# A change to a kernel

A Trainium2 kernel in Tile for eight cores. Each change is traced through the code before it is run; then its result is given, and at the end why.

## The inputs

From the reference program:

~~~python
D_MODEL = 1024
BATCH = 1
SEQ = 1024
DEPTH = 1
CHUNK = 64
HEAD_DIM = 64
SB_HEADS = 8
SB_WIDTH = SB_HEADS * HEAD_DIM
SW_Q_HEADS = 8
SW_KV_HEADS = 2
SW_GROUP = SW_Q_HEADS // SW_KV_HEADS
SW_WIDTH = SW_Q_HEADS * HEAD_DIM
SW_KV_WIDTH = SW_KV_HEADS * HEAD_DIM
WINDOW = 128
WINDOW_CHUNKS = WINDOW // CHUNK
Q_BLOCK = 128
N_BRANCH = 2
IN_WIDTH = 3 * SB_WIDTH + SW_WIDTH + 2 * SW_KV_WIDTH + N_BRANCH * D_MODEL
IN_SPLITS = (SB_WIDTH, 2 * SB_WIDTH, 3 * SB_WIDTH,
             3 * SB_WIDTH + SW_WIDTH,
             3 * SB_WIDTH + SW_WIDTH + SW_KV_WIDTH,
             3 * SB_WIDTH + SW_WIDTH + 2 * SW_KV_WIDTH,
             3 * SB_WIDTH + SW_WIDTH + 2 * SW_KV_WIDTH + D_MODEL)
PEER_HEADS = 8
PEER_NKEYS = 128
PEER_EXPERTS = PEER_NKEYS * PEER_NKEYS
PEER_QDIM = 256
PEER_HALF = PEER_QDIM // 2
PEER_TOPK = 16
PEER_BLOCK = 128
RMS_EPS = 1e-6
kernel_name = 'hybrid_sb_swa_peer_adaln_block'
_drawn_inputs = setup_float32
def setup_float32(seed: int = 0) -> dict:
    key = jax.random.key(0)
    ks = jax.random.split(key, 16)
    f32 = jnp.float32
    d = D_MODEL
    return {
        'x': jax.random.normal(ks[0], (BATCH, SEQ, d), f32),
        'c': jax.random.normal(ks[1], (BATCH, d), f32),
        'w_ada': jax.random.normal(ks[2], (DEPTH, d, 6 * d), f32) * d ** -0.5,
        'b_ada': jax.random.normal(ks[3], (DEPTH, 6 * d), f32) * 0.01,
        'norm1_g': 1.0 + 0.02 * jax.random.normal(ks[4], (DEPTH, d), f32),
        'w_in': jax.random.normal(ks[5], (DEPTH, d, IN_WIDTH), f32) * d ** -0.5,
        'sb_proj': jax.random.normal(ks[6], (DEPTH, SB_WIDTH, d), f32) * SB_WIDTH ** -0.5,
        'sw_proj': jax.random.normal(ks[7], (DEPTH, SW_WIDTH, d), f32) * SW_WIDTH ** -0.5,
        'sw_sinks': jax.random.normal(ks[8], (DEPTH, SW_Q_HEADS), f32),
        'w_out': jax.random.normal(ks[9], (DEPTH, d, d), f32) * d ** -0.5,
        'norm2_g': 1.0 + 0.02 * jax.random.normal(ks[10], (DEPTH, d), f32),
        'peer_wq': jax.random.normal(ks[11], (DEPTH, d, PEER_HEADS * PEER_QDIM), f32) * d ** -0.5,
        'peer_sub_keys': jax.random.normal(ks[12], (DEPTH, PEER_HEADS, 2, PEER_NKEYS, PEER_HALF), f32) * PEER_HALF ** -0.5,
        'peer_u': jax.random.normal(ks[13], (DEPTH, PEER_EXPERTS, d), f32) * d ** -0.5,
        'peer_v': jax.random.normal(ks[14], (DEPTH, PEER_EXPERTS, d), f32) * PEER_HEADS ** -0.5,
        'final_g': 1.0 + 0.02 * jax.random.normal(ks[15], (d,), f32),
    }
def setup_float32(seed=0):
    import zlib
    import numpy as np
    out = dict(_drawn_inputs(seed))
    spreads = {}
    factors = {'b_ada': 3.125,
     'norm1_g': 3.929,
     'sw_sinks': 187.392,
     'norm2_g': 10.487,
     'final_g': 22.541}
    for name, (base, spread) in spreads.items():
        noise = np.random.default_rng([zlib.crc32(name.encode()), seed]).standard_normal(out[name].shape)
        drawn = base * np.exp(spread * noise) if base else spread * noise
        out[name] = jnp.asarray(drawn.astype(out[name].dtype))
    for name, factor in factors.items():
        out[name] = (out[name] * factor).astype(out[name].dtype)
    return out
def setup_inputs():
    return {k: jnp.asarray(v).astype(jnp.bfloat16) for k, v in setup_float32(0).items()}
~~~

## The kernel

This version passes the check below. Parts that the changes do not touch are left out, as marked.

~~~python
from concourse import mybir
import concourse.bass as bass
BF = mybir.dt.bfloat16
H = mybir.dt.float16
F = mybir.dt.float32
FR = mybir.dt.float32r
I32 = mybir.dt.int32
A = mybir.ActivationFunctionType
O = mybir.AluOpType
X = mybir.AxisListType.X
GROUPS = [list(range(8))]
NEG = -1.0e6
# ... lines 13 to 22 left out
def kernel(tc, ins, outs):
    with tc.sbuf_pool(name="sb", bufs=1) as P, tc.psum_pool(name="ps", bufs=1) as PS:
        body(tc, ins, outs, P, PS)
def body(tc, ins, outs, P, PS, dbg=None, stop=None):
# ... lines 27 to 29 left out
    def T(shape, dt, kb, name):
        uid[0] += 1
        return P.tile(shape, dt, name=f"{name}_{uid[0]}", tag=f"{name}_{uid[0]}", offset=int(kb * KB))
    def PA(name, dt=F):
        return PS.tile([128, 1024], dt, name=name, tag="A", bufs=2)
    def PB(name, dt=F):
        return PS.tile([128, 512 if dt == F else 1024], dt, name=name, tag="B", bufs=2)
    def P1(name, tag, dt=F):
        return PS.tile([128, 512 if dt == F else 1024], dt, name=name, tag=tag, bufs=1)
# ... lines 39 to 43 left out
    ident = T([128, 128], BF, 168, "ident")
    identh = T([128, 128], H, 168.25, "identh")
    identf = T([128, 128], F, 168.5, "identf")
    sbmask = T([128, 128], BF, 169, "sbmask")
    swbias = T([128, 256], BF, 169.25, "swbias")
    iota_b = T([128, 128], BF, 169.75, "iota_b")
    modT = T([128, 8, 6], F, 170, "modT")
    smallv = T([128, 128], F, 170.25, "smallv")
    fg_b = T([128, 1024], BF, 170.75, "fg_b")
    g1_b = T([128, 1024], F, 172.75, "g1_b")
    E16 = T([16, 2, 8, 128], FR, 176.75, "E16")
    x1 = T([128, 1024], F, 184.75, "x1")
    xown = T([128, 1024], BF, 188.75, "xown")
# ... lines 57 to 61 left out
    cvec = T([128, 8], BF, 166, "cvec")
    bada = T([1, 768], BF, 0, "bada")
    gb16 = T([8, 2, 128], BF, 1.5, "gb16")
    sink1 = T([128, 1], BF, 167.75, "sink1")
    wada = T([128, 8, 768], BF, 96, "wada")
    xb = T([128, 8, 1024], BF, 80, "xb")
    wb = T([128, 8, 640], BF, 128, "wb")
    wf = T([128, 8, 640], H, 138, "wf")
    nc.sync.dma_start(out=cvec[:], in_=ins["c"][0].rearrange("(p k) -> p k", k=8))
    nc.sync.dma_start(out=bada[:], in_=ins["b_ada"][:, :])
    xv = ins["x"][0].rearrange("(a p) d -> p a d", p=128)
    wv = ins["w_ada"][0].rearrange("(p k) n -> p k n", k=8)
    for q in range(2):
        nc.sync.dma_start(out=wada[:, 4 * q:4 * q + 4, :], in_=wv[:, 4 * q:4 * q + 4, :])
    nc.sync.dma_start(out=gb16[:, 0, :], in_=ins["norm1_g"][0].rearrange("(k p) -> k p", p=128))
    nc.sync.dma_start(out=gb16[:, 1, :], in_=ins["norm2_g"][0].rearrange("(k p) -> k p", p=128))
    nc.sync.dma_start(out=sink1[:], in_=ins["sw_sinks"][0:1, 0:1].to_broadcast([128, 1]))
    for q in range(4):
        nc.sync.dma_start(out=xb[:, 2 * q:2 * q + 2, :], in_=xv[:, 2 * q:2 * q + 2, :])
    onesf = T([128, 128], F, 4, "onesf")
    zc = T([128, 128], F, 4.5, "zc")
    mf = T([128, 128], F, 5, "mf")
    iot = T([128, 128], F, 5.5, "iot")
    d0 = T([128, 256], F, 6, "d0")
    d1 = T([128, 256], F, 7, "d1")
    slopes = T([128, 8], F, 2.25, "slopes")
    slope = T([128, 1], F, 2.5, "slope")
    nhalf, phalf = smallv[:, 112:120], smallv[:, 120:128]
    g.memset(nhalf, -0.5)
    g.memset(phalf, 0.5)
    g.memset(onesf[:], 1.0)
    g.affine_select(identf[:], onesf[:], pattern=[[-1, 128]], compare_op=O.is_equal, fill=0.0, base=0, channel_multiplier=1)
    v.tensor_copy(ident[:], identf[:])
    v.tensor_copy(identh[:], identf[:])
    g.memset(zc[:], 0.0)
    g.affine_select(mf[:], zc[:], pattern=[[-1, 128]], compare_op=O.is_gt, fill=NEG, base=0, channel_multiplier=1)
    v.tensor_copy(sbmask[:], mf[:])
    g.iota(iot[:], pattern=[[1, 128]], base=0, channel_multiplier=0, allow_small_or_imprecise_dtypes=True)
    v.tensor_copy(iota_b[:], iot[:])
    for w in range(2):
        v.tensor_copy(E16[:, w, :, :], identf[0:16, 8 * w:8 * w + 8].unsqueeze(2).to_broadcast([16, 8, 128]))
    for h in range(8):
        g.memset(slopes[:, h:h + 1], -8.0 * 2.0 ** (-(h + 1)))
    nc.sync.dma_start(out=slope[:], in_=slopes[:, bass.ds(pid, 1)])
    g.iota(nidx[:], pattern=[[1, 128]], base=0, channel_multiplier=0)
    off = 0
    for a in range(8):
        n = 16 // (a + 1)
        g.iota(payl[:, off:off + n], pattern=[[1, n]], base=16 * a, channel_multiplier=0)
        off += n
    g.iota(payl[:, 42:50], pattern=[[16, 8]], base=128, channel_multiplier=0)
    with tc.high_priority(offset=-300):
        g.iota(d0[:], pattern=[[-1, 256]], base=128, channel_multiplier=1, allow_small_or_imprecise_dtypes=True)
        v.tensor_scalar(d1[:], d0[:], -1.0, None, op0=O.mult)
        v.tensor_tensor(d0[:], d0[:], d1[:], O.max)
        v.tensor_scalar(d0[:], d0[:], slope[:, 0:1], None, op0=O.mult)
        v.memset(d0[0:64, 0:64], NEG)
        v.memset(d0[0:64, 192:256], NEG)
        v.memset(d0[64:128, 0:128], NEG)
        v.tensor_copy(swbias[:], d0[:])
    csf = T([128, 8], F, 166.25, "csf")
    csh = T([128, 8], H, 166.5, "csh")
    one1 = T([1, 1], H, 166.75, "one1")
    mymod = T([128, 6], F, 167, "mymod")
    s.activation(csf[:], cvec[:], A.Silu)
    v.tensor_copy(csh[:], csf[:])
    v.memset(one1[:], 1.0)
    ps_m = PB("ps_m")
    for j in range(6):
        for k in range(8):
            pe.matmul(ps_m[:, j:j + 1], wada[:, k, j * 128:(j + 1) * 128], csh[:, k:k + 1], start=(k == 0), stop=False)
        pe.matmul(ps_m[:, j:j + 1], bada[0:1, j * 128:(j + 1) * 128], one1[:], start=False, stop=True)
    v.tensor_copy(mymod[:], ps_m[:, 0:6])
    exchange(modT[:], mymod[:], repeat="R p j -> S p R j")
    mod = modT[:].rearrange("p r j -> p (r j)")
    wi = ins["w_in"][0].rearrange("(k p) n -> p k n", p=128)
    v.tensor_copy(wb[0:1, 0, 0:1], mymod[0:1, 0:1])
    for c0, n, src in ((0, 64, pid * 64 + 1536), (64, 64, pid * 64), (128, 64, kvh * 64 + 2048), (192, 64, pid * 64 + 512),
                       (256, 64, pid * 64 + 1024), (320, 64, kvh * 64 + 2176), (384, 128, pid * 128 + 2304), (512, 128, pid * 128 + 3328)):
        nc.sync.dma_start(out=wb[:, :, c0:c0 + n], in_=wi[:, :, bass.ds(src, n)])
    urs = []
    uv = ins["peer_u"][0].rearrange("(a p) d -> p a d", p=128)
    for q in range(4):
# ... lines 145 to 150 stand in the diff
    for i in range(2):
        pe.transpose(ps_g[:, i * 8:i * 8 + 8], gb16[0:8, i, :], ident[0:8, 0:8])
    v.tensor_copy(gvec[:].rearrange("p a k -> p (a k)"), ps_g[:, 0:16])
    a1, a2 = smallv[:, 32:40], smallv[:, 40:48]
    v.scalar_tensor_tensor(a1, mod[:, 8:16], 1.0, gvec[:, 0, :], O.add, O.mult)
    v.scalar_tensor_tensor(a2, mod[:, 32:40], 1.0, gvec[:, 1, :], O.add, O.mult)
    xT = T([128, 8, 1024], BF, 112, "xT")
    jk = T([128, 1024], BF, 8, "jk")
    jk2 = T([128, 1024], BF, 10, "jk2")
    ssc = smallv[:, 0:8]
    cs16 = smallv[:, 8:24]
    rstd_c, std_c = smallv[:, 8:16], smallv[:, 16:24]
    for a in range(8):
        if a % 4 == 3:
            v.scalar_tensor_tensor(jk2[:], xb[:, a, :], 1.0, xb[:, a, :], O.mult, O.mult, accum_out=ssc[:, a:a + 1])
        else:
            s.activation(jk[:], xb[:, a, :], A.Square, accum_out=ssc[:, a:a + 1])
    for a in range(8):
        pt = P1("pt", "CD"[a % 2], BF)
        for k in range(8):
# ... lines 171 to 239 stand in the diff
        for n in range((W + 511) // 512):
            c0, c1 = n * 512, min(W, n * 512 + 512)
            pe.matmul(z[:, c0:c1], qT[:, j * 128:(j + 1) * 128], kT[1][:, c0:c1], start=True, stop=True, skip_group_check=True)
            if c1 == W:
                pe.matmul(z[:, W - 128:W], ident[:], sbmask[:], start=False, stop=True, skip_group_check=True)
        return z, W
    sinkc = smallv[:, 48:49]
    v.tensor_copy(sinkc, sink1[:])
    mx, nm, den, es = smallv[:, 56:64], smallv[:, 64:72], smallv[:, 72:80], smallv[:, 80:88]
    pw = T([128, 8, 256], H, 0, "pw")
    pT = T([128, 8, 256], H, 4, "pT")
# ... lines 251 to 258 stand in the diff
        off = 8 * KB + 512 * sum(range(j + 2, 9))
        z, W = zmm(j)
        Ls[j] = T([128, W], F, off / KB, "L")
        s.activation(Ls[j][:], z[:, 0:W], A.Softplus, scale=0.125)
    def scan(j):
        L = Ls[j]
        v.tensor_tensor_scan(L[:, ::-1], L[:, ::-1], L[:, ::-1], 0.0, O.add, O.max)
    def second(j):
        zs[j] = zmm(j)
    def weights(j):
# ... lines 269 to 275 stand in the diff
        for k in range(8):
            pe.matmul(pv[:, 0:128], xT[:, k, a * 128:(a + 1) * 128], wf[:, k, 256:384], start=(k == 0), stop=False)
        pe.matmul(pv[:, 0:128], std_r[:, a * 128:(a + 1) * 128], bias2[:, 256:384], start=False, stop=True)
        s.activation(vt[:, a, :], pv[:, 0:128], A.Copy, scale=rstd_c[:, a:a + 1])
    def window(q):
        scw = P1("scw", "CD"[q % 2])
        sv = scw[:].rearrange("p (a n) -> p a n", n=256)
        scs[q] = sv
        for b in range(2):
            a = 2 * q + b
            qb = qT[:, a * 128:(a + 1) * 128]
            if a == 0:
                pe.matmul(sv[:, b, 0:128], qb, kT[0][:, 0:128], start=True, stop=True, skip_group_check=True)
                pe.matmul(sv[:, b, 128:256], qb, kT[0][:, 0:128], start=False, stop=True, skip_group_check=True)
            else:
                pe.matmul(sv[:, b, :], qb, kT[0][:, (a - 1) * 128:(a + 1) * 128], start=(b == 0), stop=True, skip_group_check=True)
            pe.matmul(sv[:, b, :], ident[:], swbias[:], start=False, stop=True, skip_group_check=True)
    def wmax(q):
        sv = scs[q]
        if q == 0:
            v.memset(sv[:, 0, 0:128], 8 * NEG)
        hs = slice(2 * q, 2 * q + 2)
        v.tensor_reduce(mx[:, hs], sv[:, :, :], X, O.max)
        v.tensor_scalar(mx[:, hs], mx[:, hs], 0.125, sinkc, op0=O.mult, op1=O.max)
        v.tensor_scalar(nm[:, hs], mx[:, hs], -1.0, None, op0=O.mult)
    def wexp(q):
        for b in range(2):
            a = 2 * q + b
            s.activation(pw[:, a, :], scs[q][:, b, :], A.Exp, bias=nm[:, a:a + 1], scale=0.125, accum_out=den[:, a:a + 1])
    def wnorm(hf):
        hs = slice(hf * 4, hf * 4 + 4)
        s.activation(es[:, hs], nm[:, hs], A.Exp, bias=sinkc, scale=1.0)
# ... lines 308 to 314 stand in the diff
            pe.transpose(pt2[:, b * 128:(b + 1) * 128], pw[:, hf * 4 + b // 2, (b % 2) * 128:(b % 2 + 1) * 128], identh[:])
        v.tensor_copy(pT[:, hf * 4:hf * 4 + 4, :].rearrange("p a n -> p (a n)"), pt2[:])
    def turn(j):
        W = 128 * (j + 1)
# ... lines 319 to 326 stand in the diff
            pe.matmul(py[0:64, (j % 4) * 128:(j % 4 + 1) * 128], vt[:, i, 0:64], atT[:, i * 128:(i + 1) * 128], start=(i == 0), stop=(i == j))
    def outs_sw(hf, py):
        for a in range(hf * 4, hf * 4 + 4):
            o = py[64:128, (a % 4) * 128:(a % 4 + 1) * 128]
            if a > 0:
                pe.matmul(o, vt[:, a - 1, 64:128], pT[:, a, 0:128], start=True, stop=False)
            pe.matmul(o, vt[:, a, 64:128], pT[:, a, 128:256], start=(a == 0), stop=True)
# ... lines 334 to 345 stand in the diff
        for k in range(8):
            pe.transpose(pu[:, k * 128:(k + 1) * 128], urs[i // 4][:, i % 4, k * 128:(k + 1) * 128], ident[:])
        dst = UT[:, i, :, :].rearrange("p k e -> p (k e)")
        if i % 2 == 0:
# ... lines 350 to 368 stand in the diff
        window(2)
        values(4)
        first(2)
        wmax(3)
        wmax(2)
        values(3)
        first(1)
# ... lines 376 to 381 stand in the diff
        scan(1)
# ... lines 383 to 458 stand in the diff
        psm = [PA("psA"), PA("psB")]
        for n in range(2):
            r4 = slice(n * 4, n * 4 + 4)
            for i, mm in ((0, m1), (1, m2)):
                for r in range(4 * n, 4 * n + 4):
                    for q in range(4):
                        pe.matmul(psm[i][:, r * 128:(r + 1) * 128], projs[i][:, q, r * 128:(r + 1) * 128], ys[:, i, q, :], start=(q == 0), stop=(q == 3))
                v.scalar_tensor_tensor(mm[:, r4, :], gr[:, r4, i, :], 1.0, psm[i][:, n * 512:(n + 1) * 512].rearrange("p (r t) -> p r t", r=4), O.add, O.mult)
            v.tensor_tensor(mT[:, r4, :], m1[:, r4, :], m2[:, r4, :], O.add)
        ss2 = smallv[:, 88:92]
        xn2 = T([128, 1024], H, 18, "xn2")
        for n in range(2):
            cs = slice(n * 512, (n + 1) * 512)
            pso = PB("pso")
            for k in range(8):
                pe.matmul(pso[:], mT[:, k, :], wo[:, k, cs], start=(k == 0), stop=(k == 7))
# ... lines 475 to 481 stand in the diff
        g.tensor_tensor(ss2[:, 2:3], ss2[:, 2:3], smallv[:, 112:113], O.pow)
        for n in range(2):
            cs = slice(n * 512, (n + 1) * 512)
            v.tensor_scalar(xn2[:, cs], x1[:, cs], ss2[:, 2:3], None, op0=O.mult)
            ph = PB("ph", H)
            for k in range(4):
                kk = n * 4 + k
                pe.transpose(ph[:, k * 128:(k + 1) * 128], xn2[:, kk * 128:(kk + 1) * 128], identh[:])
                src = ph[:, k * 128:(k + 1) * 128]
                if k % 2 == 0:
                    v.tensor_scalar(h2h[:, kk, :], src, a2[:, kk:kk + 1], mod[:, 24 + kk:25 + kk], op0=O.mult, op1=O.add)
                else:
# ... lines 494 to 501 stand in the diff
        return
    qf = T([128, 16, 128], FR, 4, "qf")
    sc = T([128, 16, 128], F, 12, "sc")
    sci = sc[:].bitcast(I32)
    sc2 = T([128, 16, 128], F, 20, "sc2")
    tv = T([128, 8, 2, 16], F, 28, "tv")
    tvf = tv[:].rearrange("p h q a -> p (h q) a")
    for q in range(4):
        pq = PB("pq")
        for i in range(4):
            hp = q * 4 + i
            for k in range(8):
                pe.matmul(pq[:, i * 128:(i + 1) * 128], wqs[hp // 8][:, k, (hp % 8) * 128:(hp % 8 + 1) * 128], h2h[:, k, :], start=(k == 0), stop=(k == 7))
        s.copy(qf[:, q * 4:q * 4 + 4, :].rearrange("p a b -> p (a b)"), pq[:])
        psc = PB("psc")
        for i in range(4):
            hp = q * 4 + i
            pe.matmul(psc[:, i * 128:(i + 1) * 128], qf[:, hp, :], keyT[:, hp, :], start=True, stop=True)
        v.scalar_tensor_tensor(
            sci[:, q * 4:q * 4 + 4, :], psc[:].bitcast(I32).rearrange("p (a b) -> p a b", a=4), -128,
            nidx[:].unsqueeze(1).to_broadcast([128, 4, 128]), O.bitwise_and, O.bitwise_or)
        for hp in range(q * 4, q * 4 + 4):
            v.max(tvf[:, hp, 0:8], sc[:, hp, :])
            v.match_replace(sc2[:, hp, :], tvf[:, hp, 0:8], sc[:, hp, :], -1e30)
            v.max(tvf[:, hp, 8:16], sc2[:, hp, :])
    ii = T([128, 256], I32, 29, "ii")
    idxf = T([128, 8, 2, 16], F, 30, "idxf")
    v.tensor_single_scalar(ii[:], tv[:].bitcast(I32).rearrange("p h q a -> p (h q a)"), 127, O.bitwise_and)
    v.tensor_copy(idxf[:].rearrange("p h q a -> p (h q a)"), ii[:])
    cand = T([128, 8, 50], F, 4, "cand")
    cand2 = T([128, 8, 50], F, 5.75, "cand2")
    off = 0
    for a in range(8):
        n = 16 // (a + 1)
        v.tensor_tensor(cand[:, :, off:off + n], tv[:, :, 0, a:a + 1].to_broadcast([128, 8, n]), tv[:, :, 1, 0:n], O.add)
        off += n
    v.tensor_tensor(cand[:, :, 42:50], tv[:, :, 0, 8:16], tv[:, :, 1, 0:1].to_broadcast([128, 8, 8]), O.add)
    candi = cand[:].bitcast(I32)
    v.scalar_tensor_tensor(candi, candi, -256, payl[:].unsqueeze(1).to_broadcast([128, 8, 50]), O.bitwise_and, O.bitwise_or)
    bv = T([128, 8, 16], F, 7.5, "bv")
    for h in range(8):
        v.max(bv[:, h, 0:8], cand[:, h, :])
        v.match_replace(cand2[:, h, :], bv[:, h, 0:8], cand[:, h, :], -1e30)
        v.max(bv[:, h, 8:16], cand2[:, h, :])
    ex = T([128, 8, 16], F, 8, "ex")
    gd = smallv[:, 96:104]
    v.tensor_tensor(ex[:], bv[:], bv[:, :, 0:1].to_broadcast([128, 8, 16]), O.subtract)
    s.activation(ex[:], ex[:], A.Exp)
    v.tensor_reduce(gd, ex[:], X, O.add)
    v.reciprocal(gd, gd)
    ijg = T([128, 3, 128], F, 10.5, "ijg")
    v.tensor_tensor(ijg[:, 2, :].rearrange("p (h k) -> p h k", h=8), ex[:], gd.unsqueeze(2).to_broadcast([128, 8, 16]), O.mult)
    bi = T([128, 2, 128], I32, 8.5, "bi")
    rk = T([128, 2, 128], F, 9.5, "rk")
    bvi = bv[:].bitcast(I32).rearrange("p h k -> p (h k)")
    v.tensor_single_scalar(bi[:, 0, :], bvi, 0xF0, O.bitwise_and)
    v.tensor_single_scalar(bi[:, 1, :], bvi, 0x0F, O.bitwise_and)
    v.tensor_copy(rk[:], bi[:])
    sel = T([128, 16, 128], BF, 12, "sel")
    for w in range(2):
        rv = rk[:, w, :].rearrange("p (h k) -> p h k", h=8)
        for a in range(16):
            v.scalar_tensor_tensor(
                sel[:, a, :].rearrange("p (h k) -> p h k", h=8), rv, float(16 * a if w == 0 else a),
                idxf[:, :, w, a:a + 1].to_broadcast([128, 8, 16]), O.is_equal, O.mult)
        v.tensor_tensor(sel[:, 0:8, :], sel[:, 0:8, :], sel[:, 8:16, :], O.add)
        v.tensor_tensor(sel[:, 0:4, :], sel[:, 0:4, :], sel[:, 4:8, :], O.add)
        v.tensor_tensor(sel[:, 0:2, :], sel[:, 0:2, :], sel[:, 2:4, :], O.add)
        v.tensor_tensor(ijg[:, w, :], sel[:, 0, :], sel[:, 1, :], O.add)
    ijgT = T([128, 3, 128], F, 166, "ijgT")
    pij = PB("pij")
    for w in range(3):
        pe.transpose(pij[:, w * 128:(w + 1) * 128], ijg[:, w, :], identf[:])
    v.tensor_copy(ijgT[:].rearrange("p a b -> p (a b)"), pij[:, 0:384])
    Vs = [T([128, 8, 1024], BF, 64, "V"), T([128, 8, 1024], BF, 96, "V")]
    vv = ins["peer_v"][0].rearrange("(a p) d -> p a d", p=128)
    for q in range(4):
        nc.sync.dma_start(out=Vs[q // 2][:, (q % 2) * 4:(q % 2) * 4 + 4, :], in_=vv[:, q * 4:q * 4 + 4, :])
    gS = [T([128, 16, 512], H, 112, "gS"), T([128, 16, 512], H, 80, "gS")]
    grecv = [T([128, 8, 16, 64], H, 144, "grecv"), T([128, 8, 16, 64], H, 128, "grecv")]
    for hf in range(2):
        gsend = T([128, 8, 16, 64], H, 16 * hf, "gsend")
        gsv = gsend[:].rearrange("p s i t -> p (s i) t")
        for tg in range(16):
            oa = T([128, 4, 128], H, 160 + 1 * (tg % 3), "oa")
            ob = T([128, 4, 128], H, 163 + 1 * (tg % 3), "ob")
            for u in range(4):
                t = hf * 64 + tg * 4 + u
                v.tensor_scalar(oa[:, u, :], iota_b[:], ijgT[:, 0, t:t + 1], ijgT[:, 2, t:t + 1], op0=O.is_equal, op1=O.mult)
                (g if u % 2 else v).tensor_scalar(ob[:, u, :], iota_b[:], ijgT[:, 1, t:t + 1], None, op0=O.is_equal)
            pg = PB("pg1")
# ... lines 593 to 595 left out
            s.copy(dst, pg[:].rearrange("p (t n) -> p t n", t=4))
        if hf == 0:
            exchange(grecv[0][:], gsend[:], rearrange="R p S i t -> S p R i t")
    for hf in range(2):
        for e in range(0, 16, 2):
            pS = PA("pS")
# ... lines 602 to 608 left out
    def weigh(hf):
        for e in range(16):
            w = gS[hf][:, e, :].rearrange("p (r t) -> p r t", r=8)
            v.tensor_tensor(w, w, grecv[hf][:, :, e, :], O.mult)
    x2s = [T([128, 1024], F, 160, "x2")] * 2
    ofs = [T([128, 1024], BF, 164, "of")] * 2
    xgs = [T([128, 1024], F, 32, "xg")] * 2
    s3 = smallv[:, 104:112]
    oalls = [T([128, 8, 1024], BF, 40, "oall")] * 2
    def produce(hf, gq):
        ysend = T([128, 8, 2, 64], H, 8 * hf + 2 * gq, "ysend")
        yr = T([128, 8, 2, 64], H, 16 + 8 * hf + 2 * gq, "yr")
        for b in range(2):
            dt = 2 * gq + b
            pV = P1("pV", "CD"[b])
# ... lines 624 to 627 left out
            if b == 0:
                v.tensor_scalar(dst, src, mod[:, 40 + dt:41 + dt], None, op0=O.mult)
            else:
                s.activation(dst, src, A.Copy, scale=mod[:, 40 + dt:41 + dt])
        exchange(yr[:], ysend[:], rearrange="R p S k t -> S p R k t")
        return yr
    def consume(hf, gq, yr):
        hs = slice(hf * 64, hf * 64 + 64)
        cs = slice(gq * 256, (gq + 1) * 256)
        x2, of, xg, oall = x2s[hf], ofs[hf], xgs[hf], oalls[hf]
        for w in (4, 2, 1):
            v.tensor_tensor(yr[:, 0:w], yr[:, 0:w], yr[:, w:2 * w], O.add)
        po = PB("po", H)
        for b in range(2):
            pe.transpose(po[hs, b * 128:(b + 1) * 128], yr[:, 0, b, :], identh[:])
        v.tensor_tensor(x2[hs, cs], po[hs, 0:256], x1[hs, cs], O.add)
        s.activation(of[hs, cs], x2[hs, cs], A.Square, scale=1.0 / 32.0, accum_out=s3[hs, gq:gq + 1])
        v.tensor_tensor(xg[hs, cs], x2[hs, cs], fg_b[hs, cs], O.mult)
        if gq == 3:
            v.tensor_reduce(s3[hs, 4:5], s3[hs, 0:4], X, O.add)
            v.tensor_scalar(s3[hs, 4:5], s3[hs, 4:5], 1e-6, None, op0=O.add)
            g.tensor_tensor(s3[hs, 4:5], s3[hs, 4:5], smallv[hs, 112:113], O.pow)
            v.tensor_scalar(of[hs, 0:640], xg[hs, 0:640], s3[hs, 4:5], None, op0=O.mult)
# ... lines 651 to 654 left out
    with tc.manual_schedule(**ordered):
        held = None
        for hf in range(2):
            for gq in range(4):
                yr = produce(hf, gq)
                if held is not None:
                    consume(*held)
                else:
                    weigh(1)
                held = (hf, gq, yr)
        consume(*held)
~~~

## The check

Each version is built for the chip and then run in the instruction-level simulator with its race detector on. The run must end, and the outputs must be finite and agree with the reference within bounds. A version can fail by a data race, a semaphore race, a deadlock, NaN or inf, wrong values, a read of memory that it has not written, or a refusal by the build. The simulator fills memory that was never written with NaN and refuses most reads of bytes that still belong to an earlier tile. Tile gives a tile its slot at its first write; tiles of one tag take their slots in the order in which the code first writes them, while other ready work may be reordered; a deadlock over slots is found when the kernel is built.

## Change 1, to the kernel above

~~~diff
--- before.py
+++ after.py
@@ -145,6 +145,8 @@
         ur = T([128, 4, 1024], BF, (64, 72, 96, 104)[q], "ur")
         nc.sync.dma_start(out=ur[:], in_=uv[:, 4 * q:4 * q + 4, :])
         urs.append(ur)
+    kraw = T([128, 16, 128], BF, 92, "kraw")
+    nc.sync.dma_start(out=kraw[:], in_=ins["peer_sub_keys"][0].rearrange("h q n c -> n (h q) c"))
     nc.sync.dma_start(out=xown[:], in_=ins["x"][0, bass.ds(pid * 128, 128), :])
     nc.sync.dma_start(out=fg_b[:], in_=ins["final_g"][:].unsqueeze(0).to_broadcast([128, 1024]))
     ps_g = PB("ps_g", BF)
@@ -171,69 +173,85 @@
             pe.transpose(pt[:, k * 128:(k + 1) * 128], xb[:, a, k * 128:(k + 1) * 128], ident[:])
         (s.copy if a == 7 else v.tensor_copy)(xT[:, :, a * 128:(a + 1) * 128], pt[:].rearrange("p (k t) -> p k t", k=8))
     sh = T([128, 8, 2], BF, 167.25, "sh")
-    v.tensor_copy(sh[:, :, 0], mod[:, 0:8])
-    v.tensor_tensor(sh[:, :, 1], mod[:, 0:8], sh[:, :, 0], O.subtract)
     bias2 = T([2, 384], FR, 88, "bias2")
-    ps_b1, ps_b2 = PB("ps_b1"), PB("ps_b2")
-    for k in range(8):
-        v.tensor_scalar(wf[:, k, 0:256], wb[:, k, 0:256], a1[:, k:k + 1], None, op0=O.mult)
-        pe.matmul(ps_b1[0:2, 0:256], sh[:, k, :], wb[:, k, 0:256], start=(k == 0), stop=(k == 7))
-    v.tensor_copy(bias2[:, 0:256], ps_b1[0:2, 0:256])
-    for k in range(8):
-        v.tensor_scalar(wf[:, k, 256:640], wb[:, k, 256:640], a1[:, k:k + 1], None, op0=O.mult)
-        pe.matmul(ps_b2[0:2, 0:128], sh[:, k, :], wb[:, k, 256:384], start=(k == 0), stop=(k == 7))
-    v.tensor_copy(bias2[:, 256:384], ps_b2[0:2, 0:128])
-    gbias = smallv[:, 24:26]
-    ps_b3 = PB("ps_b3")
-    for j in range(2):
-        for k in range(8):
-            pe.matmul(ps_b3[:, j:j + 1], wb[:, k, 384 + 128 * j:512 + 128 * j], sh[:, k, 0:1], start=(k == 0), stop=(k == 7))
-    v.tensor_scalar(gbias, ps_b3[:, 0:2], 0.5, None, op0=O.mult)
-    v.tensor_scalar(cs16.rearrange("p (a b) -> p a b", a=2), ssc.unsqueeze(1).to_broadcast([128, 2, 8]), 1.0 / 1024.0, 1e-6, op0=O.mult, op1=O.add)
-    g.tensor_tensor(cs16, cs16, smallv[:, 112:128], O.pow)
-    ps_t = PB("ps_t")
-    pe.transpose(ps_t[0:16, 0:128], cs16, identf[:])
-    row16 = T([16, 128], FR, 3, "row16")
-    v.tensor_copy(row16[:], ps_t[0:16, 0:128])
+    row16 = T([16, 128], FR, 31, "row16")
+    row8 = T([16, 128], FR, 167.5, "row8")
+    row8f = T([16, 128], F, 31.5, "row8f")
     rstd_b = T([128, 1024], F, 80, "rstd_b")
     std_r = T([2, 1024], FR, 84, "std_r")
-    for n in range(2):
-        ps_r, ps_s = P1("ps_r", "C"), P1("ps_s", "D")
-        for b in range(4):
-            bs = slice(b * 128, (b + 1) * 128)
-            pe.matmul(ps_r[:, bs], E16[:, 0, 4 * n + b, :], row16[:], start=True, stop=True)
-            pe.matmul(ps_s[:, bs], E16[:, 1, 4 * n + b, :], row16[:], start=True, stop=True)
-        s.copy(rstd_b[:, n * 512:(n + 1) * 512], ps_r[:])
-        v.tensor_copy(std_r[:, n * 512:(n + 1) * 512], ps_s[0:2, :])
-    ps_t2 = PB("ps_t2")
-    pe.transpose(ps_t2[0:8, 0:128], mod[:, 16:24], identf[:])
-    row8 = T([16, 128], FR, 167.5, "row8")
-    row8f = T([16, 128], F, 3.5, "row8f")
-    v.memset(row8f[:], 0.0)
-    v.tensor_copy(row8f[0:8, :], ps_t2[0:8, 0:128])
-    v.tensor_copy(row8[:], row8f[:])
-    for n in range(2):
-        ps_g1 = PB("ps_g1")
-        for a in range(4):
-            pe.matmul(ps_g1[:, a * 128:(a + 1) * 128], E16[:, 0, 4 * n + a, :], row8[:], start=True, stop=True)
-        s.mul(g1_b[:, n * 512:(n + 1) * 512], ps_g1[:], 0.5)
     qT = T([128, 1024], FR, 148, "qT")
     kT = [T([128, 1024], FR, 184.75, "kT"), T([128, 1024], FR, 152, "kT")]
+    gbias = smallv[:, 24:26]
+    E = mybir.EngineType
+    ordered = dict(engines={E.PE, E.DVE, E.Activation, E.Pool})
+    def main(pp, i, n):
+        for k in range(8):
+            pe.matmul(pp[:, i * 512:(i + 1) * 512], wf[:, k, i * 128:(i + 1) * 128], xT[:, k, n * 512:(n + 1) * 512], start=(k == 0), stop=False)
+    def close(pp, i, n):
+        o = pp[:, i * 512:(i + 1) * 512]
+        ns = slice(n * 512, (n + 1) * 512)
+        pe.matmul(o, bias2[:, i * 128:(i + 1) * 128], std_r[:, ns], start=False, stop=True)
+        if i == 0:
+            v.tensor_tensor(qT[:, ns], o, rstd_b[:, ns], O.mult)
+        else:
+            for b, ks in ((1, slice(64, 128)), (0, slice(0, 64))):
+                v.tensor_tensor(kT[b][ks, ns], o[ks], rstd_b[ks, ns], O.mult)
+    def spread(n):
+        ps_r, ps_s = P1("ps_r", "C"), P1("ps_s", "D")
+        for ps_, w in ((ps_s, 1), (ps_r, 0)):
+            for b in range(4):
+                pe.matmul(ps_[:, b * 128:(b + 1) * 128], E16[:, w, 4 * n + b, :], row16[:], start=True, stop=True)
+        v.tensor_copy(std_r[:, n * 512:(n + 1) * 512], ps_s[0:2, :])
+        s.copy(rstd_b[:, n * 512:(n + 1) * 512], ps_r[:])
     v.memset(kT[0][64:128, :].bitcast(F), 0.0)
     v.memset(kT[1][0:64, :].bitcast(F), 0.0)
-    for n in (1, 0):
-        pp = PA("pp")
-        for i in (1, 0):
-            o = pp[:, i * 512:(i + 1) * 512]
+    v.memset(row8f[:], 0.0)
+    with tc.manual_schedule(**ordered):
+        v.tensor_scalar(cs16.rearrange("p (a b) -> p a b", a=2), ssc.unsqueeze(1).to_broadcast([128, 2, 8]), 1.0 / 1024.0, 1e-6, op0=O.mult, op1=O.add)
+        g.tensor_tensor(cs16, cs16, smallv[:, 112:128], O.pow)
+        v.tensor_copy(sh[:, :, 0], mod[:, 0:8])
+        v.tensor_tensor(sh[:, :, 1], mod[:, 0:8], sh[:, :, 0], O.subtract)
+        ps_b1 = PB("ps_b1")
+        for k in range(8):
+            v.tensor_scalar(wf[:, k, 0:256], wb[:, k, 0:256], a1[:, k:k + 1], None, op0=O.mult)
+        for k in range(8):
+            pe.matmul(ps_b1[0:2, 0:256], sh[:, k, :], wb[:, k, 0:256], start=(k == 0), stop=(k == 7))
+        ps_t = PB("ps_t")
+        pe.transpose(ps_t[0:16, 0:128], cs16, identf[:])
+        pp1, pp0 = PA("pp1"), PA("pp0")
+        main(pp1, 1, 1)
+        v.tensor_copy(row16[:], ps_t[0:16, 0:128])
+        v.tensor_copy(bias2[:, 0:256], ps_b1[0:2, 0:256])
+        spread(1)
+        main(pp1, 0, 1)
+        spread(0)
+        close(pp1, 1, 1)
+        main(pp0, 1, 0)
+        close(pp1, 0, 1)
+        for k in range(8):
+            v.tensor_scalar(wf[:, k, 256:640], wb[:, k, 256:640], a1[:, k:k + 1], None, op0=O.mult)
+        close(pp0, 1, 0)
+        main(pp0, 0, 0)
+        close(pp0, 0, 0)
+        ps_b2 = PB("ps_b2")
+        for k in range(8):
+            pe.matmul(ps_b2[0:2, 0:128], sh[:, k, :], wb[:, k, 256:384], start=(k == 0), stop=(k == 7))
+        v.tensor_copy(bias2[:, 256:384], ps_b2[0:2, 0:128])
+    def late():
+        ps_b3 = PB("ps_b3")
+        for j in range(2):
             for k in range(8):
-                pe.matmul(o, wf[:, k, i * 128:(i + 1) * 128], xT[:, k, n * 512:(n + 1) * 512], start=(k == 0), stop=False)
-            pe.matmul(o, bias2[:, i * 128:(i + 1) * 128], std_r[:, n * 512:(n + 1) * 512], start=False, stop=True)
-            ns = slice(n * 512, (n + 1) * 512)
-            if i == 0:
-                v.tensor_tensor(qT[:, ns], o, rstd_b[:, ns], O.mult)
-            else:
-                for b, ks in ((1, slice(64, 128)), (0, slice(0, 64))):
-                    v.tensor_tensor(kT[b][ks, ns], o[ks], rstd_b[ks, ns], O.mult)
+                pe.matmul(ps_b3[:, j:j + 1], wb[:, k, 384 + 128 * j:512 + 128 * j], sh[:, k, 0:1], start=(k == 0), stop=(k == 7))
+        v.tensor_scalar(gbias, ps_b3[:, 0:2], 0.5, None, op0=O.mult)
+        ps_t2 = PB("ps_t2")
+        pe.transpose(ps_t2[0:8, 0:128], mod[:, 16:24], identf[:])
+        v.tensor_copy(row8f[0:8, :], ps_t2[0:8, 0:128])
+        v.tensor_copy(row8[:], row8f[:])
+        for n in range(2):
+            ps_g1 = PB("ps_g1")
+            for a in range(4):
+                pe.matmul(ps_g1[:, a * 128:(a + 1) * 128], E16[:, 0, 4 * n + a, :], row8[:], start=True, stop=True)
+            s.mul(g1_b[:, n * 512:(n + 1) * 512], ps_g1[:], 0.5)
     def zmm(j):
         z = PA("z")
         W = 128 * (j + 1)
@@ -251,8 +269,7 @@
     vt = T([128, 8, 128], H, 156, "vt")
     gs = T([128, 8, 2, 128], H, 158, "gs")
     gr = T([128, 8, 2, 128], H, 162, "gr")
-    yT = T([128, 1024], H, 92, "yT")
-    ybuf = T([128, 8, 128], H, 94, "ybuf")
+    yT = T([128, 1024], H, 89.5, "yT")
     UT = T([128, 16, 8, 128], BF, 32, "UT")
     Ls, zs, ats, scs = {}, {}, {}, {}
     def first(j):
@@ -269,7 +286,7 @@
         z, W = zs[j]
         L = Ls[j]
         v.scalar_tensor_tensor(L[:], z[:, 0:W], 0.125, L[:], O.mult, O.subtract)
-        ats[j] = T([128, 1024], H, 26.5 + 2 * (j % 2), "at")
+        ats[j] = T([128, W], H, (20, 19.25, 18.5, 16.75, 15.5, 13.5, 28.5, 26.5)[j], "at")
         s.activation(ats[j][:, 0:W], L[:], A.Exp)
     def values(a):
         pv = PB("pv")
@@ -308,7 +325,7 @@
         v.tensor_tensor(den[:, hs], den[:, hs], es[:, hs], O.add)
         v.reciprocal(den[:, hs], den[:, hs])
         for a in range(hf * 4, hf * 4 + 4):
-            v.tensor_scalar(pw[:, a, :], pw[:, a, :], den[:, a:a + 1], None, op0=O.mult)
+            g.tensor_scalar(pw[:, a, :], pw[:, a, :], den[:, a:a + 1], None, op0=O.mult)
     def wturn(hf):
         pt2 = PB("pt2", H)
         for b in range(8):
@@ -319,8 +336,8 @@
         pt = PB("pt", H)
         for i in range(j + 1):
             pe.transpose(pt[:, i * 128:(i + 1) * 128], ats[j][:, i * 128:(i + 1) * 128], identh[:])
-        atT = T([128, 1024], H, 184.75 + 2 * (j % 2), "atT")
-        (s.copy if j % 2 else v.tensor_copy)(atT[:, 0:W], pt[:, 0:W])
+        atT = T([128, W], H, (13.25, 12.75, 12, 10.75, 9.5, 8, 186.75, 184.75)[j], "atT")
+        (v.tensor_copy if j % 2 else s.copy)(atT[:, 0:W], pt[:, 0:W])
         return atT
     def outs_sb(j, atT, py):
         for i in range(j + 1):
@@ -334,12 +351,13 @@
     def gates(i):
         n, j = i // 2, i % 2
         pv = PB("pvg")
-        cs = slice(384 + 128 * j, 512 + 128 * j)
-        ts = slice(n * 512, (n + 1) * 512)
-        for k in range(8):
-            pe.matmul(pv[:], wf[:, k, cs], xT[:, k, ts], start=(k == 0), stop=(k == 7))
+        for k in range(8):
+            pe.matmul(pv[:], wf[:, k, 384 + 128 * j:512 + 128 * j], xT[:, k, n * 512:(n + 1) * 512], start=(k == 0), stop=(k == 7))
+        return pv
+    def gates2(i, pv):
+        n, j = i // 2, i % 2
         gt = T([128, 512], H, 136 + j, "gt")
-        v.tensor_tensor(gt[:], pv[:], rstd_b[:, ts], O.mult)
+        v.tensor_tensor(gt[:], pv[:], rstd_b[:, n * 512:(n + 1) * 512], O.mult)
         s.activation(gs[:, 4 * n:4 * n + 4, j, :], gt[:].rearrange("p (a t) -> p a t", a=4), A.Tanh, bias=gbias[:, j:j + 1], scale=0.5)
     def uturn(i, tag="C"):
         pu = P1("pu", tag, BF)
@@ -350,19 +368,18 @@
             v.tensor_copy(dst, pu[:])
         else:
             s.copy(dst, pu[:])
-    E = mybir.EngineType
-    ordered = dict(engines={E.PE, E.DVE, E.Activation, E.Pool})
+    h = {}
     with tc.manual_schedule(**ordered):
         first(7)
+        values(7)
         first(6)
         scan(7)
-        values(7)
+        values(6)
         first(5)
         scan(6)
-        values(6)
+        values(5)
         first(4)
         scan(5)
-        values(5)
         window(3)
         first(3)
         scan(4)
@@ -376,6 +393,8 @@
         scan(3)
         values(2)
         first(0)
+        wexp(3)
+        wexp(2)
         scan(2)
         second(7)
         values(1)
@@ -383,76 +402,87 @@
         second(6)
         values(0)
         weights(7)
-        wexp(3)
-        wexp(2)
         scan(0)
+        late()
         window(1)
         window(0)
-        gates(0)
+        g0 = gates(0)
         weights(6)
         wmax(1)
+        wexp(1)
+        second(5)
+        gates2(0, g0)
+        h[7] = turn(7)
+        weights(5)
         wmax(0)
+        wexp(0)
+        g1 = gates(1)
         wnorm(1)
-        for j in range(7, -1, -1):
-            if j % 4 == 3:
-                py = P1("py", "D") if j == 3 else None
-            if j == 6:
-                wturn(1)
-            if j == 5:
-                wturn(0)
-                py = P1("py", "D")
-                outs_sb(7, held[7], py)
-                outs_sb(6, held[6], py)
-                outs_sw(1, py)
-            if j == 7:
-                held = {}
-            if j > 1:
-                second(j - 2)
-            held[j] = turn(j)
-            if j == 7:
-                wexp(1)
-                wexp(0)
-                wnorm(0)
-            if j > 1:
-                weights(j - 2)
-            if 5 <= j:
-                gates(8 - j)
-            elif j > 0:
-                uturn(4 - j)
-            if j < 6:
-                outs_sb(j, held[j], py)
-            if j == 3:
-                outs_sw(0, py)
-            if j % 4 == 0:
-                s.copy(yT[:, j * 128:(j + 4) * 128], py[:])
+        second(4)
+        h[6] = turn(6)
+        gates2(1, g1)
+        wnorm(0)
+        weights(4)
+        py = P1("py", "D")
+        outs_sb(7, h[7], py)
+        g2 = gates(2)
+        second(3)
+        h[5] = turn(5)
+        weights(3)
+        outs_sb(6, h[6], py)
+        gates2(2, g2)
+        second(2)
+        h[4] = turn(4)
+        weights(2)
+        outs_sb(5, h[5], py)
+        g3 = gates(3)
+        second(1)
+        wturn(1)
+        weights(1)
+        outs_sb(4, h[4], py)
+        second(0)
+        gates2(3, g3)
         exchange(gr[:], gs[:], rearrange="R p S j t -> S p R j t")
+        weights(0)
+        outs_sw(1, py)
+        s.copy(yT[:, 512:1024], py[:])
+        h[3] = turn(3)
+        uturn(0)
+        h[2] = turn(2)
+        uturn(1)
+        wturn(0)
+        py = P1("py", "D")
+        outs_sb(3, h[3], py)
+        uturn(2)
+        h[1] = turn(1)
+        outs_sb(2, h[2], py)
+        h[0] = turn(0)
+        outs_sw(0, py)
+        uturn(3)
+        outs_sb(1, h[1], py)
+        outs_sb(0, h[0], py)
+        s.copy(yT[:, 0:512], py[:])
+        ybuf = T([128, 8, 128], H, 184.75, "ybuf")
         exchange(ybuf[:], yT[:].rearrange("p (a t) -> p a t", t=128), rearrange="R p S t -> S p R t")
-        for i in range(4, 9):
+        for i in range(4, 12):
             uturn(i, "CD"[i % 2])
     projs = [T([128, 4, 1024], BF, 128, "projs"), T([128, 4, 1024], BF, 176.75, "projs")]
     wo = T([128, 8, 1024], BF, 112, "wo")
     for i, n in enumerate(("sb_proj", "sw_proj")):
         nc.sync.dma_start(out=projs[i][:], in_=ins[n][0].rearrange("(q p) n -> p q n", p=128))
     nc.sync.dma_start(out=wo[:], in_=ins["w_out"][0].rearrange("(k p) n -> p k n", p=128))
-    kraw = T([128, 16, 128], BF, 144, "kraw")
-    nc.sync.dma_start(out=kraw[:], in_=ins["peer_sub_keys"][0].rearrange("h q n c -> n (h q) c"))
     wqs = [T([128, 8, 1024], BF, 64, "wq"), T([128, 8, 1024], BF, 96, "wq")]
     wqv = ins["peer_wq"][0].rearrange("(k p) n -> p k n", p=128)
-    v.tensor_copy(wqs[0][0:1, 0, 0:1], ybuf[0:1, 0, 0:1])
+    for q in range(4):
+        v.tensor_copy(wqs[q // 2][0:1, 0, (q % 2) * 512:(q % 2) * 512 + 1], ybuf[0:1, 0, 0:1])
     for q in range(4):
         nc.sync.dma_start(out=wqs[q // 2][:, :, (q % 2) * 512:(q % 2 + 1) * 512], in_=wqv[:, :, q * 512:(q + 1) * 512])
-    keyT = T([128, 16, 128], FR, 148, "keyT")
-    for q in range(2):
-        pk = P1("pk", "C", BF)
-        for i in range(8):
-            pe.transpose(pk[:, i * 128:(i + 1) * 128], kraw[:, q * 8 + i, :], ident[:])
-        s.copy(keyT[:, q * 8:q * 8 + 8, :].rearrange("p a b -> p (a b)"), pk[:])
     with tc.manual_schedule(**ordered):
         ys = T([128, 2, 4, 128], H, 84, "ys")
         for i in range(2):
             yv = ybuf[64 * i:64 * i + 64].rearrange("p (q b) t -> p b q t", b=2)
             v.tensor_copy(ys[0:64, i], yv[:, 0])
-            s.copy(ys[64:128, i], yv[:, 1])
+            v.tensor_copy(ys[64:128, i], yv[:, 1])
         m1 = T([128, 8, 128], F, 8, "m1")
         m2 = T([128, 8, 128], F, 12, "m2")
         mT = T([128, 8, 128], H, 16, "mT")
@@ -475,7 +505,7 @@
             v.tensor_tensor(x1[:, cs], pso[:], g1_b[:, cs], O.mult)
             v.tensor_tensor(x1[:, cs], x1[:, cs], xown[:, cs], O.add)
             s.activation(xn2[:, cs], x1[:, cs], A.Square, scale=1.0 / 32.0, accum_out=ss2[:, n:n + 1])
-        for i in range(9, 13):
+        for i in (12, 13):
             uturn(i, "CD"[i % 2])
         h2h = T([128, 8, 128], H, 156, "h2h")
         v.scalar_tensor_tensor(ss2[:, 2:3], ss2[:, 0:1], 1e-6, ss2[:, 1:2], O.add, O.add)
@@ -494,8 +524,14 @@
                     s.activation(h2h[:, kk, :], src, A.Identity, bias=mod[:, 24 + kk:25 + kk], scale=a2[:, kk:kk + 1])
     every = T([128, 8, 8, 128], H, 128, "every")
     exchange(every[:], h2h[:], repeat="R p k t -> S p R k t")
-    for i in range(13, 16):
+    for i in (14, 15):
         uturn(i, "CD"[i % 2])
+    keyT = T([128, 16, 128], FR, 148, "keyT")
+    for q in range(2):
+        pk = P1("pk", "C", BF)
+        for i in range(8):
+            pe.transpose(pk[:, i * 128:(i + 1) * 128], kraw[:, q * 8 + i, :], ident[:])
+        s.copy(keyT[:, q * 8:q * 8 + 8, :].rearrange("p a b -> p (a b)"), pk[:])
     if stop == "x1":
         for n_, t_ in (("d_x1", x1), ("d_q", qT), ("d_k", kT), ("d_gr", gr), ("d_yb", ybuf)):
             dbg(n_, t_)
~~~

### Trace

1. Hunks in order.
- `kraw` moves to 92 KB, and its DMA is traced early.
- The bias, rstd and projection code becomes a manual block with `main`, `close`, `spread`, plus a later `late()`. `row16` moves to 31 KB and `row8f` to 31.5 KB.
- `yT` moves to 89.5 KB, and `ybuf` leaves 94 KB.
- `at` and `atT` get width W and per-j offsets.
- The `pw` scaling moves to `g`. The copy engines in `turn` swap.
- `gates` splits in two.
- The attention block is unrolled, `ybuf` is made at 184.75 KB, and `uturn(4..11)` closes it.
- Four seed copies into `wqs` replace one. The `ys` copies are all on `v`.
- `uturn` 12, 13 sit in the third block and 14, 15 after it. `keyT` is built after them.

2. `kraw` is 16*128*2 = 4 KB at 92..96 and `xb` is 16 KB at 80..96. Its DMA is traced before the transposes and Squares of `xb`. Does that lock? The readers of `xb` need `ident`, PSUM C/D and `ssc`, and none needs `kraw`. The DMA can be held until `xb` is released while the other work goes on. Later neighbours are `rstd_b` 80..84, `std_r` 84..88, `bias2` 88..89.5 and `yT` 89.5..91.5. `ys` takes 84..86 once `std_r` is finished. None touches 92..96, so `kraw` survives to `keyT`.

3. First manual block, PSUM. `ps_b1` and `ps_t` take the two B slots. `pp1` and `pp0` take the two A slots, with i=0 and i=1 in separate 2 KiB banks. `start=(k == 0)` for i=0 therefore cannot clear the open group of i=1. `spread(1)` writes D then C; `spread(0)` reuses D after the DVE copy to `std_r[:, 512:1024]` and C after the ACT copy. DVE order is row16, bias2, std_r(1), std_r(0), then the `close` reads; PE order is spread(1), main, spread(0), close. Every wait points backward. `bias2[:, 0:256]` and both halves of `std_r` are written before their closes. `wf` columns 0:256 are written before `main`, and 256:640 before `values` and `gates`.

4. `row8` is 512 bytes at 167.5..168 and covers `sink1` at 167.75. The copy `v.tensor_copy(sinkc, sink1[:])` is now traced before `late()` writes `row8`, so release comes first. `row8f` is zeroed on all 16 rows before rows 0:8 are filled, so the K=16 matmul reads no unwritten row.

5. L tiles: j=7 8..12, j=6 12..15.5, j=5 15.5..18.5, j=4 18.5..21, j=3 21..23. `at` 7 is 26.5..28.5 and `at` 6 is 28.5..30.25, which are free. `at` 5 is 13.5..15 inside L6, whose last read is the Exp of `weights(6)`, earlier on ACT. `at` 4 (15.5..16.75) and `at` 3 (16.75..17.75) lie in L5, finished by `weights(5)`. `at` 2, 1, 0 (18.5..20.25) lie in L4, finished by `weights(4)`. `atT` 5, 4, 3 (8..11.75) lie in L7. `atT` 2, 1, 0 fill 12..13.5, below `at` 5. `atT` 7 and 6 (184.75..188.5) lie in `kT[0]`, whose last reader is `window(0)`, before `turn(7)`. These all fit.

6. `g.tensor_scalar(pw...)` has SBUF operands only: `pw` and the pointer scalar `den`. Those operands are legal for GpSimd, which must avoid PSUM.

7. D in the second block: `py` is first written after `scs[0]` was read by `wexp(0)`. The second `py` follows `s.copy(yT[:, 512:1024], py[:])`. C is used by `uturn(0..3)` after the window tiles. `h[7]` is set before `outs_sb(7, h[7], py)`. No backward wait appears.

8. `ybuf` is 8*128*2 = 2 KB at 184.75..186.75. `atT` 7 was last read by `outs_sb(7...)`, so its slot is free. What comes next there? `x1 = T([128, 1024], F, 184.75, "x1")` is 4 KB, 184.75..188.75. Its first write, `v.tensor_tensor(x1[:, cs], pso[:], g1_b[:, cs], O.mult)`, needs every reader of `ybuf` finished.

9. Who reads `ybuf`? The `ys` copies do, early in the third block, and so do four seeds: `v.tensor_copy(wqs[q // 2][0:1, 0, ...], ybuf[0:1, 0, 0:1])`. q=0 and 1 go to `wqs[0]` at 64..80, over `urs[0]` and `urs[1]`, whose last users are `uturn(0..7)` in the second block. Those can run.

10. q=2 and 3 go to `wqs[1]`, 8*1024*2 = 16 KB at 96..112. That covers `urs[2]` (96..104) and `urs[3]` (104..112). `urs[2]` is finished by `uturn(11)`. `urs[3]` is read through `urs[i // 4]` for i = 12, 13, 14, 15. So the seed for q=2, the first write of `wqs[1]`, waits for `uturn(15)`, even if it may be scheduled after the third block.

11. Can `uturn(12..15)` finish before the `x1` write? Third-block DVE order is: ys, m1/m2, mT, the two `x1` writes per n, then the copy in `uturn(12, "C")`, which for even i is `v.tensor_copy(dst, pu[:])`. PE can issue the transposes of 12 into C. `uturn(14)` also uses tag C with `bufs=1`, so it needs that DVE copy of 12. The copy sits behind the `x1` write in the fixed DVE order. On the D side, `uturn(13)` ends in `s.copy`, behind the ACT Square that reads `x1`.

12. The cycle is thus: `x1` first write → `ybuf` release → seed of `wqs[1]` → `urs[3]` release → `uturn(14)` transposes → slot C release → DVE copy of `uturn(12)` → `x1` first write. Is there a way out through reordering? The block fixes PE, DVE, Activation and Pool, so the copy cannot pass `x1`. Before the change it did not close: `ybuf` was at 94 KB, away from `x1`, and only `wqs[0]` read it. `wqs[1]` was first written by a sync DMA that nothing in the block waited on.

13. Remaining: `keyT` at 148..156 follows `qT` and `kT[1]`. `every` at 128..144 follows projs[0], gt and wf. Both are fine but are reached after the cycle. Lines 475 to 481 are partly unseen, but the diff shows the `x1` writes ahead of `uturn(12)`.

14. Weighing: the early block and the small offsets hold. The slot cycle through `ybuf` and `wqs[1]` holds on every schedule, and would be expected at build time, before any value is computed. The remaining doubt is how the builder treats fixed offsets. Forecast: deadlock over slots.

Verdict before the run: it deadlocks (chance of passing: 7 in 100).

### Result

The version deadlocked.

~~~text
concourse.bass_interp.DeadlockException: Deadlock detected!
Tile V_119_1630 (needed by I-1632, InstDMACopy from kernel.py::615) is waiting for a slot of tag 'V_119' (without tag= or offset=, a tile's tag is its name) of pool 'sb' (bufs=1); live tiles on the bytes of that tag's free slots: wq_94_1111.
Tile wq_95_1112 (needed by I-1115, InstTensorCopy from kernel.py::477) is waiting for a slot of tag 'wq_95' (without tag= or offset=, a tile's tag is its name) of pool 'sb' (bufs=1); live tiles on the bytes of that tag's free slots: ur_40_270.
Tile x1_12_111 (needed by I-1213, InstTensorTensor from kernel.py::505) is waiting for a slot of tag 'x1_12' (without tag= or offset=, a tile's tag is its name) of pool 'sb' (bufs=1); live tiles on the bytes of that tag's free slots: ybuf_90_1019.
Tile pu_1277 (needed by I-1278, InstMatmult from kernel.py::365) is waiting for a slot of tag 'C' of pool 'ps' (bufs=1); all of that tag's slots are held by pu_1228.
Tile pu_1287 (needed by I-1288, InstMatmult from kernel.py::365) is waiting for a slot of tag 'D' of pool 'ps' (bufs=1); all of that tag's slots are held by pu_1238.
If the tiles on a line above must be live at the same time, raise bufs= for their tag or give some of them another tag.
If tiles on the same bytes must be live at the same time, give one of them other bytes, for example with offset= or a larger ring window.
Core 0, ins I-1119, InstDMACopy from kernel.py::479 deadlocked waiting for instruction I-1115, InstTensorCopy from kernel.py::477 to complete in instruction I-1119
Core 0, ins I-1120, InstDMACopy from kernel.py::479 deadlocked waiting for instruction I-1116, InstTensorCopy from kernel.py::477 to complete in instruction I-1120
Core 0, ins I-1214, InstTensorTensor from kernel.py::506 deadlocked waiting for instruction I-1213, InstTensorTensor from kernel.py::505 to complete in instruction I-1214
[cut]
~~~

## Trying a fix

Step 12 found this cycle: `wq_95` waits on `ur_40`, `x1_12` on `ybuf_90`, and `pu_1277` and `pu_1287` on C and D. Seeds q=2 and 3 tie `ybuf` to `wqs[1]`. Dropping those two frees `ybuf` and keeps its address and both `wqs[0]` seeds.

~~~diff
--- before.py
+++ after.py
@@ -474,5 +474,5 @@
     wqs = [T([128, 8, 1024], BF, 64, "wq"), T([128, 8, 1024], BF, 96, "wq")]
     wqv = ins["peer_wq"][0].rearrange("(k p) n -> p k n", p=128)
-    for q in range(4):
+    for q in range(2):
         v.tensor_copy(wqs[q // 2][0:1, 0, (q % 2) * 512:(q % 2) * 512 + 1], ybuf[0:1, 0, 0:1])
     for q in range(4):
~~~

`ybuf` is then read only by the `ys` copies and two seeds into `wqs[0]`, whose bytes `uturn(7)` frees, so `x1` can start and `uturn(12)` can drain. The DMAs into `wqs[1]` still wait for `uturn(15)`, but nothing in the block needs them. No bytes move. The risk is a wrong value or race that the deadlock hid, in the rewritten early blocks; the offsets recounted fit, which outweighs it. Chance of passing: 86 in 100.

The patched version passed the check.

The run confirms that the build completes and the outputs pass once `wqs[1]` loses its two seeds; the patched version was not run on a chip. The patch cures the fault. It gives up those seeds' tie to `ybuf`, while the DMAs into `wqs[1]` still wait for `uturn(15)`. Giving `ybuf` bytes that `x1` does not cover would also cut the cycle; no run tested that.

## Why change 1 failed

Tile needs a slot at a tile's first write, and earlier tiles on overlapping bytes must be released first. That rule comes from the message and from the section on the check. Before the change `ybuf` lay at 94 KB, clear of `x1`, and the first write of `wqs[1]` was a sync DMA that read nothing of `ybuf`.

On a chip. The build stops while the instructions are being ordered, so no program exists and nothing reaches a chip.

The trace in hindsight. Step 12 decided it, built on steps 8 to 11. The passing run agrees: without the seeds for q = 2 and 3 the cycle is gone. Step 7 names the wrong tile for slot D: `"CD"[q % 2]` puts `scs[0]` in C and `scs[1]` in D, so `py` waits for `wexp(1)`, which is also coded earlier. Step 12 says that before the change only `wqs[0]` read `ybuf`; the `ys` copies read it too, and the reader tied to `wqs[0]` was one seed copy. Step 13 calls lines 475 to 481 partly unseen, but the hunk that starts at line 475 prints all seven. Step 14's doubt about how fixed offsets are treated is settled: the message names live tiles on the bytes of a tag's free slots. Its view that the early block and the small offsets hold is borne out by the patched version, which passed with both unchanged.

To carry over. When a tile with a fixed offset moves onto another tile's bytes, list all its readers, seed copies included, and for each reader's own output find whose release it needs. Then check that this release is not coded behind the second tile's first write on a fixed-order engine.
